# A change to a kernel

A Trainium2 kernel in raw Bass for eight cores. Each change is traced through the code before it is run; then its result is given, and at the end why.

## The inputs

From the reference program:

~~~python
D_MODEL = 1024
BATCH = 8
SEQ = 2048
DEPTH = 1
DEC_BATCH = 128
DEC_SEQ = 1
PAST_LEN = 16384
PAGE_SIZE = 128
D_CONV = D_MODEL
CONV_WIDTH = 31
D_POOL = D_MODEL
POOL_WINDOWS = (2, 4, 8, 16)
POOL_GROUPS = len(POOL_WINDOWS)
POOL_GW = D_POOL // POOL_GROUPS
POOL_MAX = 16
D_FF = ((8 * D_MODEL // 3 + 127) // 128) * 128
N_MOD = 9
D_IN = 2 * D_CONV + D_POOL + 2 * D_MODEL
DN_ALPHA = (2.0 * DEPTH) ** 0.25
DN_BETA = (8.0 * DEPTH) ** -0.25
FFN_RES = 0.5
LN_EPS = 1e-5
kernel_name = "gated_conv_pool_macaron_decoder_step"
def setup_inputs(seed: int = 0) -> dict:
    key = jax.random.key(seed)
    ks = jax.random.split(key, 32)
    f32 = jnp.float32
    def nrm(k, shape, scale):
        return jax.random.normal(k, shape, f32) * scale
    def gain(k, shape):
        return 1.0 + 0.05 * jax.random.normal(k, shape, f32)
    L = DEPTH
    return {
        "x_prompt": nrm(ks[0], (BATCH, SEQ, D_MODEL), 1.0),
        "x_sample": nrm(ks[1], (DEC_BATCH, DEC_SEQ, D_MODEL), 1.0),
        "state_conv": nrm(ks[2], (L, DEC_BATCH, CONV_WIDTH - 1, D_CONV), 0.5),
        "state_pool": nrm(ks[3], (L, DEC_BATCH, POOL_MAX - 1, D_POOL), 1.0),
        "c_prompt": nrm(ks[4], (BATCH, D_MODEL), 1.0),
        "c_sample": nrm(ks[5], (DEC_BATCH, D_MODEL), 1.0),
        "w_ada": nrm(ks[6], (L, D_MODEL, N_MOD * D_MODEL), 0.5 * D_MODEL ** -0.5),
        "b_ada": nrm(ks[7], (L, N_MOD * D_MODEL), 0.01),
        "ffn1_w_in": nrm(ks[8], (L, D_MODEL, 2 * D_FF), D_MODEL ** -0.5),
        "ffn1_w_out": nrm(ks[9], (L, D_FF, D_MODEL), DN_BETA * D_FF ** -0.5),
        "ln1_g": gain(ks[10], (L, D_MODEL)),
        "ln1_b": nrm(ks[11], (L, D_MODEL), 0.02),
        "w_in": nrm(ks[12], (L, D_MODEL, D_IN), D_MODEL ** -0.5),
        "conv_w": nrm(ks[13], (L, CONV_WIDTH, D_CONV), CONV_WIDTH ** -0.5),
        "conv_b": nrm(ks[14], (L, D_CONV), 0.02),
        "conv_ln_g": gain(ks[15], (L, D_CONV)),
        "conv_ln_b": nrm(ks[16], (L, D_CONV), 0.02),
        "w_conv_out": nrm(ks[17], (L, D_CONV, D_MODEL), D_CONV ** -0.5),
        "pool_w": nrm(ks[18], (L, POOL_GROUPS, POOL_GW, POOL_GW), POOL_GW ** -0.5),
        "pool_scale": 1.0 + 0.1 * jax.random.normal(ks[19], (L, D_POOL), f32),
        "w_pool_out": nrm(ks[20], (L, D_POOL, D_MODEL), D_POOL ** -0.5),
        "w_out": nrm(ks[21], (L, D_MODEL, D_MODEL), DN_BETA * D_MODEL ** -0.5),
        "ln2_g": gain(ks[22], (L, D_MODEL)),
        "ln2_b": nrm(ks[23], (L, D_MODEL), 0.02),
        "ffn2_w_in": nrm(ks[24], (L, D_MODEL, 2 * D_FF), D_MODEL ** -0.5),
        "ffn2_w_out": nrm(ks[25], (L, D_FF, D_MODEL), DN_BETA * D_FF ** -0.5),
        "ln3_g": gain(ks[26], (L, D_MODEL)),
        "ln3_b": nrm(ks[27], (L, D_MODEL), 0.02),
    }
~~~

## The kernel

This version passes the check below. Parts that the changes do not touch are left out, as marked.

~~~python
import numpy as np
from contextlib import ExitStack
import concourse.bass as bass
import concourse.mybir as mybir
from concourse.bass_utils import run_bass_kernel_spmd
F32 = mybir.dt.float32
BF16 = mybir.dt.bfloat16
AF = mybir.ActivationFunctionType
ALU = mybir.AluOpType
AX = mybir.AxisListType
D = 1024
KC = 8
DFF = 2816
FC = 22
NP = 1024
# ... lines 16 to 22 left out
NQ = 4
NM = 256
NG = 32
ND = 9
GHAL = 8
# ... lines 28 to 37 left out
        self.W = w
# ... lines 39 to 42 left out
GA = Grp("a", 1044, 348)
# ... lines 44 to 50 left out
        self.met = {}
    def mark(self, *keys, step=1):
        self.n += step
        for k in keys:
            self.at[k] = self.n
        return self.sem, step
    def wait_ge(self, e, key):
        v = self.known.get(key, 0) if not self.known else self.known[key]
        if self.met.get(id(e), 0) < v:
            self.met[id(e)] = v
            e.wait_ge(self.sem, v)
# ... lines 62 to 64 left out
def emit(tables):
# ... lines 66 to 96 left out
    npp_d = dout("npp", [128, KC * NQ * UH])
    gls_d = dout("gls_o", [128, KC * SW])
    ups_d = dout("ups_o", [128, KC * SW])
    ncs_d = dout("ncs", [SW, 29, D])
    nps_d = dout("nps", [SW, 14, D])
    xr_d = {(n, i): dscr("xr%d%s" % (i, n), [KC, 128, g.W], F32)
            for n, g in (("a", GA), ("b", GB)) for i in (1, 2)}
    wp_dr = dscr("wp_dr", [2, 128, SLOT], BF16)
    tp_dr = dscr("tp_dr", [NG, 128, 36 * 32], BF16)
    es = ExitStack()
    with es:
        def sb(name, shape, dt=F32):
            return es.enter_context(nc.sbuf_tensor(name, list(shape), dt))
        ones_bf = sb("ones_bf", [128, 128], BF16)
        bones = sb("bones_sb", [128, 128], BF16)
        mask = sb("mask_sb", [128, 32, 4], BF16)
        cwv = sb("cwv", [128, NG, 36], BF16)
        cpv = sb("cpv", [128, 3, NG])
        pT = sb("pT", [128, 80])
        baT = sb("baT", [128, 72])
        cws = sb("cws", [128, KC, 31])
        modT = sb("modT", [128, 72, 17])
        cin = sb("cin", [128, KC, 17])
        cT = sb("cT", [128, KC, 17], BF16)
        invc = sb("invc_sb", [128, 4, 4, 4])
        epsT = sb("epsT", [128, 2])
        h_t = {"a": sb("hA", [128, KC, GA.W], BF16), "b": sb("hB", [128, KC, GB.W], BF16)}
        VB = sb("VB", [128, KC * GA.W])
        VS = sb("VS", [128, NG * (GHAL + NM)], BF16)
        ring = sb("ring", [128, NSLOT, SLOT], BF16)
        scr = [sb("scr0", [128, GA.W]), sb("scr1", [128, GA.W])]
        XS = sb("XS", [128, 3, GA.W])
        mean_sb = sb("mean_sb", [128, GA.W])
        rstd_sb = sb("rstd_sb", [128, GA.W])
        R = sb("R", [128, 22976], BF16)
        poolw = sb("poolw", [128, 4, 2, 256], BF16)
        ghalo = sb("ghalo", [128, NG, GHAL], BF16)
        uhalo = sb("uhalo", [128, KC, NQ, UH])
        gls = sb("gls", [128, KC, SW])
        ups = sb("ups", [128, KC, SW])
        ctx = sb("ctx", [128, KC, SW])
        mpv = sb("mpv", [128, KC, SW])
        csb = sb("csb", [128, KC, SW])
        sbf = sb("sbf", [128, KC, 2, SW], BF16)
        ncp_sb = sb("ncp_sb", [128, KC, NQ, 8])
        ts = sb("ts", [128, 6, SW])
        ps = es.enter_context(nc.psum_tensor("ps", [128, 8, 512], F32))
        def hid(g, j):
# ... lines 145 to 151 stand in the diff
        tst = VS[:, 0:7 * 1152].rearrange("p (s n) -> p s n", n=1152)
        conv = VB[:, 0:8192].rearrange("p (g n) -> p g n", n=NM)
        sqc = [scr[i // 2][:, (i % 2) * 512:(i % 2) * 512 + 512] for i in range(4)]
        xs_bf = XS[:, :, :].rearrange("p s n -> p (s n)").bitcast(BF16)
        toep = [xs_bf[:, i * 1152:(i + 1) * 1152] for i in range(5)] + [
            poolw[:, :, :, :].rearrange("p a b n -> p (a b n)")[:, 0:1152], cwv[:, :, :].rearrange("p g n -> p (g n)")]
        XV = VB[:, :].rearrange("p (c n) -> p c n", n=GA.W)
        hpre = R[:, 14616:14616 + 8352].rearrange("p (c n) -> p c n", n=GA.W)
        shb = cin[:, :, :].rearrange("p c t -> p (c t)").bitcast(BF16)[:, 0:KC * 17].rearrange("p (c t) -> p c t", t=17)
        pre = [XS[:, i, :] for i in range(3)] + [mean_sb[:, :], rstd_sb[:, :]] + [
            R[:, 8352 + 2088 * i:8352 + 2088 * i + 2088].bitcast(F32) for i in range(3)]
        s1, s2 = mean_sb[:, 0:512], rstd_sb[:, 0:512]
        cms, crs = mean_sb[:, 512:512 + NM], rstd_sb[:, 512:512 + NM]
        rflat = ring[:, :, :].rearrange("p s n -> p (s n)")
        hflat = h_t["a"][:, :, :].rearrange("p c n -> p (c n)")
        tsqv = VS[:, 2816:2816 + KC * 192].rearrange("p (c n) -> p c n", n=192)
        kn = lambda a, n: a.rearrange("p (k n) -> p k n", n=n)
        mslot = [poolw[:, :, :, :].rearrange("p a b n -> p (a b n)").bitcast(F32), mean_sb[:, 0:NP], rstd_sb[:, 0:NP]]
        def wsums(base):
            return [{i: kn(base[:, (i - 1) * 1024:i * 1024], 256) for i in (1, 2, 3, 4)},
                    {1: kn(base[:, 4176:5200], 256), 4: kn(base[:, 5200:6224], 256),
                     2: kn(VS[:, 6264:7288], 256), 3: kn(VS[:, 7288:8312], 256)}]
        wsum = {"f1b": wsums(VS), "f2a": wsums(VS), "f2b": wsums(xs_bf)}
        snap = {"s16": [scr[0][:, 0:522], scr[0][:, 522:1044]], "s167": [scr[1][:, 0:522], scr[1][:, 522:1044]],
                "s1": [poolw[:, :, :, :].rearrange("p a b n -> p (a b n)").bitcast(F32)[:, 0:522],
                         cwv[:, :, :].rearrange("p g n -> p (g n)").bitcast(F32)[:, 0:522]]}
        xsl = XS[:, :, :].rearrange("p s n -> p (s n)")
        class Quad:
            def __init__(self, g, hh, tbufs, other, xb, yb, cb):
                self.H = (NP + SW if g.s else NP) // 2
                self.nh = len(yb)
                self.w = self.H // self.nh
                self.hh, self.xb, self.yb, self.cb = hh, xb, yb, cb
                H, W = self.H, 2 * self.H
                self.W = W
                self.b11, self.b12 = hh[:, 0:4, 0:H], hh[:, 0:4, H:W]
                self.b21, self.b22 = hh[:, 4:8, 0:H], hh[:, 4:8, H:W]
                self.t1, self.t2, self.t4 = [kn(a[:, 0:4 * H], H) for a in tbufs]
                self.t3 = self.b12
                self.first = other[:, 6:8, :].rearrange("p c n -> p (c n)").bitcast(F32)
            def bank(self, banks):
                return ps[:, banks[0]:banks[0] + self.nh, 0:self.w]
            def snap(self, name, u):
                return (self.first if name == "s16" and u == 0 else snap[name][u % 2])[:, 0:self.H]
            def split(self, a):
                return a.rearrange("p (t n) -> p t n", n=self.w)
        thirds = lambda base: [base[:, i * 2088:(i + 1) * 2088] for i in range(3)]
        Q1 = Quad(GB, h_t["b"], [xs_bf[:, 4176:6224], xs_bf[:, 0:2048], xs_bf[:, 2048:4096]], h_t["a"], ([0], [1]), [2], [3])
        QA = Quad(GA, h_t["a"], thirds(xs_bf), h_t["b"], ([0, 1], [2, 3]), [6, 7], [4, 5])
        QB = Quad(GB, h_t["b"], thirds(VS), h_t["a"], ([0], [1]), [2], [3])
        def wblock(v):
            return v[:, 0:4, 0:256], v[:, 4:8, 0:256], v[:, 0:4, 256:512], v[:, 4:8, 256:512]
        def chunk(base, g, c):
            return base[:, c * g.W:(c + 1) * g.W]
        def hp(c):
            return hpre[:, c, :]
        def pb(b, g):
            return ps[:, 3 * b:3 * b + g.nt, 0:g.NB]
        def pbs(b):
            return ps[:, 3 * b + 2, 328:344]
        def P3(ap, g):
            return ap.rearrange("p (t n) -> p t n", n=g.NB)
        def bank(b, g):
            return [(ps[:, 3 * b + i, 0:n], c0, n) for i, (c0, n) in enumerate(g.tiles)]
        def modp(m, c):
            return modT[:, m * 8 + c, 0:1]
        def mods(m, c):
            return modT[:, m * 8 + c, 1:17]
        def pv(name, c):
            i = PV[name] * 8 + c
            return pT[:, i:i + 1]
        def pooled(g, c):
            return pool3[:, c * g.W:(c + 1) * g.W]
# ... lines 225 to 230 stand in the diff
            out = []
            while c0 < c1:
                t, o = divmod(c0, g.NB)
                n = min(c1 - c0, g.NB - o)
                out.append((ps[:, 3 * b + t, o:o + n], c0, n))
                c0 += n
            return out
        def fold_src(half):
            o = FO if half else 0
            return VS[:, o:o + SLOT]
        def fold_dst(n):
            return mean_sb[:, 0:1024].bitcast(BF16)[:, (n % 4) * 512:(n % 4) * 512 + 512]
        sx480 = h_t["b"][:, :, :].rearrange("p c n -> p (c n)")[:, 0:2 * KC * 480].bitcast(F32).rearrange("p (c n) -> p c n", n=480)
        sx240 = VS[:, 0:2 * KC * 240].bitcast(F32).rearrange("p (c n) -> p c n", n=240)
        ADA_AT = {("ma", "b", 2): 11, ("ma", "b", 4): 12, ("ma", "b", 6): 13, ("ma", "a", 0): 14, ("ma", "a", 2): 15,
                  ("mb", "b", 5): 16, ("mb", "a", 1): 17}
        def paced(st, u):
            if u <= DETOUR:
                return 1 if u < (GB if st == "f2a" else GA).nt else 0
            return 2 if u == FC - 1 else 1 - u % 2
        MID_FOLDS = [(), (), (0,), (3,), (6,), (9,), (12,), (15,)]
        FOLDS = [(), (), (1, 2), (4, 5), (7, 8), (10, 11), (13, 14), ()]
        GATE = {2: 0.5 / ALPHA, 5: 0.5 / ALPHA, 8: 0.5 / ALPHA}
        UORD = (6, 0, 4, 2, 7, 1, 5, 3)
        SLAST = {"o1a": "1a", "o1b": "1b", "ma": "2a", "mb": "2b", "o2a": "3a"}
        TPARTS = ((0, 512), (512, 320), (832, 192))
        YSLOTS = [[xsl[:, 0:512], xsl[:, 512:1024]], [xsl[:, 1024:1344], xsl[:, 1344:1664]],
                  [xsl[:, 1664 + 192 * i:1856 + 192 * i] for i in range(7)]]
        signals = {}
        def signal(name):
            if name not in signals:
                signals[name] = Signal(es.enter_context(nc.semaphore(name)), tables.get(name, {}))
            return signals[name]
        P = signal("pe_acc")
        A = signal("act_out")
        V = signal("dve_out")
        def DM(name):
            return signal("d_" + name)
        ring_uses = {}
        ring_known = tables.get("ring_uses", {})
        def rslot(key):
            return ring_known.get(key, 0) % NSLOT
        def wsig(key, h):
            return DM("w%d%d" % (rslot(key), h))
        def wv(key, kn, cw):
            return ring[:, rslot(key), 0:kn * cw].rearrange("p (k n) -> p k n", n=cw)
        def ring_slots(i):
            return [s for s in range(NSLOT) if s * SLOT < (i + 1) * 2816 and i * 2816 < (s + 1) * SLOT]
# ... lines 279 to 302 left out
        def tensor_program(e):
# ... lines 304 to 466 left out
                        p5(u - 1)
                        hook(u - 1)
                        p4(u - 1)
                    if u < FC:
                        p6(u)
                    if u > 0:
                        p3(u - 1)
                    if u < FC:
                        p2(u)
                        p7(u)
            def h_ready(g, ln, k):
                if ln == "0a":
                    (A if k in (1, 4, 6) else V).wait_ge(e, ("h", ln, k))
                else:
                    A.wait_ge(e, ("h", ln, k))
                if g.s:
                    V.wait_ge(e, ("hs", ln, 7 if ln == "0a" else k))
                    V.wait_ge(e, ("hpad", ln))
            def ffn_out(g, st, fin, hook, mid=None):
                for oc in range(KC):
                    key = (st, oc)
                    v = wv(key, FC, 128)
                    take_group(oc % 2, g, V, ("v", st, oc))
                    for k in range(FC):
                        if k % 11 == 0:
                            wsig(key, k // 11).wait_ge(e, key)
                        if oc == 0:
                            V.wait_ge(e, ("hid", fin, k))
                        if mid is not None and k == FC // 2:
                            mid(oc)
                        ins = mmk(bank(oc % 2, g), v[:, k, :], hid(g, k), k, FC)
                        if k == 10:
                            ins.then_inc(*P.mark(("lo", key)))
                    ins.then_inc(*P.mark(("o", st, oc), ("hi", key)))
                    hook(oc)
            def fold_step(n):
                half, c = divmod(n, KC)
                gi, ic = divmod(c, 2)
                src = fold_src(half).rearrange("p (k n) -> p k n", n=512)
                V.wait_ge(e, ("poolw", 2 * gi + 1))
                DM("s_wp%d" % half).wait_ge(e, half)
                take([6 + c % 2], A, ("fold", n))
                e.matmul(ps[:, 6 + c % 2, :], poolw[:, gi, 0, ic * 128:(ic + 1) * 128], src[:, 2 * gi, :],
                         start=True, stop=False)
                e.matmul(ps[:, 6 + c % 2, :], poolw[:, gi, 1, ic * 128:(ic + 1) * 128], src[:, 2 * gi + 1, :],
                         start=False, stop=True).then_inc(*P.mark(("fold", n)))
            def conv_unit(st, u):
                take([6 + u % 2], A, ("csq", st, 2 * u + 1))
# ... lines 515 to 521 stand in the diff
                                       GP[:, gi, GHAL - d:GHAL - d + NM], start=(d == 0), stop=(d == ND - 1))
                ins.then_inc(*P.mark(("conv", st, u)))
            def conv_ln(st):
                V.wait_ge(e, ("cacc", st))
                DM("s_v").wait_ge(e, 0)
                take([6], V, ("cvar", st))
                for t in range(2):
                    ins = e.matmul(ps[:, 6, :], bones[:, :], scb[:, t].rearrange("p a n -> p (a n)"),
                                   start=(t == 0), stop=(t == 1))
                ins.then_inc(*P.mark(("cst", st)))
                yield
                for k in range(NG // 2 + 1):
                    yield
            def sample_conv():
                yield
                V.wait_ge(e, "sbf")
                take([7], V, "sst")
                for c in range(KC):
                    ins = e.matmul(ps[:, 7, 0:32], ones_bf[:, :], sbf[:, c].rearrange("p a n -> p (a n)"),
                                   start=(c == 0), stop=(c == KC - 1))
                ins.then_inc(*P.mark("sst"))
                yield
                yield
            def proj(key, b, g, cc, rhs, before=None, order=None, done=(), free=False):
                v = wv(key, KC, 512)
                order = list(range(KC)) if order is None else list(order)
                for n, k in enumerate(order):
                    wsig(key, k // 4).wait_ge(e, key)
                    if before is not None:
                        before(k)
                    ins = mmk(bank(b, g), v[:, k, cc * 128:(cc + 1) * 128], rhs(k), n, KC)
                    if free and k == 3 and n < KC - 1:
                        ins.then_inc(*P.mark(("lo", key)))
                ins.then_inc(*P.mark(*done, *([("hi", key)] if free else []), *([("lo", key)] if free and order[-1] == 3 else [])))
            def gated(st, g, w_g0, ykey, name, rhs, before, order):
                hh = h_t[g.name]
                for half in range(2):
                    gk, yk = (st, "g%d" % (w_g0 + half)), (st, ykey, half)
                    for cc in range(4):
                        oc = half * 4 + cc
                        take_group(0, g, A, ("tanh", st, name, oc))
                        proj(gk, 0, g, cc, lambda k: hh[:, k, :], done=[("ga", st, name, oc)], free=cc == 3)
                        if oc > 0:
                            bg.step(2)
                        take_group(1, g, V, ("gm", st, name, oc))
                        proj(yk, 1, g, cc, rhs, before, order, [("gy", st, name, oc)], cc == 3)
                        if (st, name, oc) in ADA_AT:
                            ada(ADA_AT[st, name, oc], direct=xs_bf[:, 0:SLOT])
                        bg.step(2 if oc else 3)
            def mixer(st, g, ln):
# ... lines 572 to 584 left out
                for i, c in enumerate(UORD):
# ... lines 586 to 603 left out
                gated(st, g, 8, "po", "b", lambda c: pooled(g, c), pooled_ready, UORD)
                bg.drain()
                gated(st, g, 6, "co", "a", lambda c: chunk(VS, g, c), silu_ready, None)
                for oc in range(KC):
                    take_group(oc % 2, g, V, ("v", st, oc))
                    proj((st, "o", oc // 4), oc % 2, g, oc % 4, lambda c: pooled(g, c),
# ... lines 610 to 677 left out
        def scalar_program(e):
# ... lines 679 to 786 left out
            def conv_ln(st, g):
# ... lines 788 to 796 left out
                for k in range(NG // 2 + 1):
                    u = k - 1
                    if u >= 0:
                        c = u // 2
                        for t in range(2):
                            gi = 2 * u + t
                            V.wait_ge(e, ("cn", st, u))
                            if gi == 0:
# ... lines 805 to 807 left out
                            act(slst[:, c % 4, gi % 4, :], conv[:, gi, :], AF.Silu, ("cs", st, gi),
                                bias=cpv[:, 2, gi:gi + 1], scale=cpv[:, 1, gi:gi + 1])
# ... lines 810 to 835 left out
            def mixer(st, g, behind, other):
# ... lines 837 to 847 left out
                def conv_unit(u):
# ... lines 849 to 859 left out
                    for t in range(2):
                        gi = 2 * u + t
                        pc = ps[:, 6 + u % 2, t * NM:(t + 1) * NM]
                        act(conv[:, gi, :], pc, AF.Identity, ("cv", st, gi), bias=cpv[:, 0, gi:gi + 1])
                        act(sq[:, t * NM:(t + 1) * NM], pc, AF.Square, ("csq", st, gi), bias=cpv[:, 0, gi:gi + 1])
                for i, c in enumerate(UORD):
# ... lines 866 to 868 left out
                    if i >= 2:
                        V.wait_ge(e, ("pl", st, UORD[i - 2]))
# ... lines 871 to 875 left out
                    if g.s:
                        for q in range(NQ):
# ... lines 878 to 992 left out
        def vector_program(e):
# ... lines 994 to 1127 left out
            def sums(g, st, name, oc, r0, n):
# ... lines 1129 to 1131 left out
                for i in range(2):
# ... lines 1133 to 1143 left out
                    last = oc == KC - 1
                    tt(hh[:, i, r0:r0 + n] if last else acc, first, a, ALU.add, ("ls" if i else "la", st, oc),
                       *([("sum", name)] if i and last else []))
# ... lines 1147 to 1194 left out
            def build_toep(gi):
                o = tst[:, gi % 7, :]
                DM("s_w").wait_ge(e, 1)
                if gi >= 7:
                    DM("tw%d" % (gi % 7)).wait_ge(e, gi - 7)
                tt(o.rearrange("p (d c q) -> p d c q", d=ND, q=4), mask[:, :, :].unsqueeze(1).to_broadcast([128, ND, 32, 4]),
                   cwv[:, gi, :].rearrange("p (d q) -> p d q", q=4).unsqueeze(2).to_broadcast([128, ND, 32, 4]),
                   ALU.mult, ("toep", gi))
# ... lines 1203 to 1229 left out
                yield
                b2 = lambda a: a.unsqueeze(1).to_broadcast([128, 2, NM])
                for k in range(NG // 2 + 1):
                    if k < NG // 2:
                        cu = conv[:, 2 * k:2 * k + 2, :]
                        tt(cu, cu, b2(cms), ALU.subtract, ("cc", st, k))
                        A.wait_ge(e, ("crstd", st))
                        V.wait_ge(e, ("cc", st, k))
                        tt(cu, cu, b2(crs), ALU.mult, ("cn", st, k))
                    yield
            def sample_conv():
                stt(csb[:, :, :], gls[:, :, :], 1.0, cws[:, :, 30:31].to_broadcast([128, KC, SW]), ALU.mult, ALU.mult, "sc0")
                V.wait_ge(e, "sc0")
                tt(csb[:, :, :], csb[:, :, :], ctx[:, :, :], ALU.add, "sc1")
                V.wait_ge(e, "sc1")
                cpy(sbf[:, :, 0, :], csb[:, :, :], "sc2")
                tt(sbf[:, :, 1, :], csb[:, :, :], csb[:, :, :], ALU.mult, "sbf")
                yield
                t0, t1 = ts[:, 0, :], ts[:, 1, :]
                so = ps[:, 7, 0:32]
                P.wait_ge(e, "sst")
                cpy(t0, so[:, 0:16], "st0")
                V.wait_ge(e, "st0")
                tt(t1, t0, t0, ALU.mult, "st1")
                V.wait_ge(e, "st1")
                tt(t1, so[:, 16:32], t1, ALU.subtract, "svar", ("sst"))
                yield
                b3 = lambda t: t.unsqueeze(1).to_broadcast([128, KC, SW])
                p3 = lambda nm: pT[:, PV[nm] * 8:PV[nm] * 8 + 8].unsqueeze(2).to_broadcast([128, KC, SW])
                cs = csb[:, :, :]
                V.wait_ge(e, "sbf")
                tt(cs, cs, b3(t0), ALU.subtract, "sc3")
                A.wait_ge(e, "srstd")
                V.wait_ge(e, "sc3")
                tt(cs, cs, b3(t1), ALU.mult, "sc4")
                V.wait_ge(e, "sc4")
                tt(cs, cs, p3("cln_g"), ALU.mult, "sc5")
                V.wait_ge(e, "sc5")
                tt(cs, cs, p3("cln_b"), ALU.add, "scn")
                yield
            def conv_sums(st, u):
                if u == 0:
                    return
                cu = lambda w: conv[:, 2 * w:2 * w + 2, :].rearrange("p t n -> p (t n)")
                l2 = lambda a: a.rearrange("p (t n) -> p t n", t=2)
                last = u == NG // 2 - 1
                A.wait_ge(e, ("csq", st, 2 * u + 1))
# ... lines 1277 to 1285 stand in the diff
                gi = c // 2
                w = POOL_W[gi]
                b = i % 2
                first = st == "ma"
                U, Pp, Q = UPQ[:, 3 * b], UPQ[:, 3 * b + 1], UPQ[:, 3 * b + 2]
# ... lines 1291 to 1296 stand in the diff
                    V.wait_ge(e, "uh0")
                if w == 2:
                    tt(pl4[:, 1:4], U[:, 0:3, UH:UR], U[:, 1:4, UH:UR], ALU.subtract, ("pl0", st, c))
                    tt(pl4[:, 0], U[:, 3, UH - 1:UR - 1], U[:, 0, UH:UR], ALU.subtract, ("pl1", st, c), ("pl", st, c))
                    if first:
                        V.wait_ge(e, ("pl1", st, c))
                        mset(pl4[:, 0, 0:1], 0.0, ("pl", st, c))
                    if g.s:
                        V.wait_ge(e, ("sps", c))
                        tt(pl[:, NP:NP + SW], mpv[:, c, :], ups[:, c, :], ALU.subtract, ("pl", st, c))
                    return
                tt(Pp[:, 1:4, 2:UR], U[:, 1:4, 2:UR], U[:, 0:3, 2:UR], ALU.add, ("p2a", st, c))
                tt(Pp[:, 0, 2:UR], U[:, 0, 2:UR], U[:, 3, 1:UR - 1], ALU.add, ("p2", st, c))
                V.wait_ge(e, ("p2", st, c))
                tt(Q[:, 2:4, 3:UR], Pp[:, 2:4, 3:UR], Pp[:, 0:2, 3:UR], ALU.add, ("p4a", st, c))
                tt(Q[:, 0:2, 3:UR], Pp[:, 0:2, 3:UR], Pp[:, 2:4, 2:UR - 1], ALU.add, ("p4", st, c))
                V.wait_ge(e, ("p4", st, c))
                Sb = Q
                if w >= 8:
                    tt(Pp[:, :, 4:UR], Q[:, :, 4:UR], Q[:, :, 3:UR - 1], ALU.add, ("p8", st, c))
                    V.wait_ge(e, ("p8", st, c))
                    Sb = Pp
                if w >= 16:
                    tt(Q[:, :, UH:UR], Pp[:, :, UH:UR], Pp[:, :, UH - 2:UR - 2], ALU.add, ("p16", st, c))
                    V.wait_ge(e, ("p16", st, c))
                    Sb = Q
                stt(pl4, Sb[:, :, UH:UR], 1.0 / w, U[:, :, UH:UR], ALU.mult, ALU.subtract, ("pl2", st, c), ("pl", st, c))
                if first:
                    t16 = ts[:, 2, :].rearrange("p (q m) -> p q m", q=4)
                    DM("s_k").wait_ge(e, 2)
                    if i > 0:
                        V.wait_ge(e, ("pl", st, UORD[i - 1]))
                    tt(t16, Sb[:, :, UH:UH + 4], invc[:, gi], ALU.mult, ("t16", c))
                    V.wait_ge(e, ("t16", c))
                    V.wait_ge(e, ("pl2", st, c))
                    tt(pl4[:, :, 0:4], t16, U[:, :, UH:UH + 4], ALU.subtract, ("pl", st, c))
                if g.s:
                    V.wait_ge(e, ("sps", c))
                    stt(pl[:, NP:NP + SW], ups[:, c, :], 1.0 / w - 1.0, mpv[:, c, :], ALU.mult, ALU.add, ("pl", st, c))
            def gated(st, g, name):
                for oc in range(KC):
                    if oc > 0:
                        bg.step(2)
                    z = scr[oc % 2][:, 0:g.W]
                    m1 = m1_of(g, oc)
                    A.wait_ge(e, ("tanh", st, name, oc))
                    P.wait_ge(e, ("gy", st, name, oc))
                    if name == "b":
                        if oc >= 5:
                            A.wait_ge(e, ("cs", st, min(NG - 1, (oc + 1) * g.W // NM)))
                        V.wait_ge(e, ("pl", st, UORD[7]))
                        stt(P3(m1, g), P3(z, g), 1.0, pb(1, g), ALU.add, ALU.mult, ("gm", st, name, oc), ("gz", st, name, oc))
                    else:
                        stt(P3(z, g), P3(z, g), 1.0, pb(1, g), ALU.add, ALU.mult, ("gm", st, name, oc))
                        V.wait_ge(e, ("gm", st, name, oc))
                        V.wait_ge(e, ("gm", st, "b", oc))
                        tt(pooled(g, oc), z, m1, ALU.add, ("mg", st, oc), ("gz", st, name, oc))
                        if st == "mb" and 3 <= oc <= 6:
                            if oc == 3:
                                P.wait_ge(e, ("ada", 17))
                                for c in range(KC):
                                    A.wait_ge(e, ("h", "2a", c))
                                    V.wait_ge(e, ("hs", "2a", c))
                                V.wait_ge(e, ("hpad", "2a"))
                            token_sum(QA, "f2a", oc - 2)
                    if (st, name, oc) in ADA_AT:
                        ada(ADA_AT[st, name, oc])
                    bg.step(2 if oc else 3)
            def mixer(st, g, name, xsig):
                if st == "ma":
                    P.wait_ge(e, ("fold", 15))
                    mset(GP[:, :, 0:GHAL], 0.0, ("ghal", st))
                else:
                    P.wait_ge(e, ("gy", "ma", "a", 7))
                    cpy(GP[:, :, 0:GHAL], ghalo[:, :, :], ("ghal", st))
                for c in range(KC):
# ... lines 1373 to 1383 stand in the diff
                           z[:, 0:n1].rearrange("p (t n) -> p t n", n=g.NB), ALU.mult, ("glu0", st, c))
                        tt(s_[:, n1:NP], ps[:, 5, 0:NP - n1], z[:, n1:NP], ALU.mult, ("glus", st, c))
                        tt(gls[:, c, :], pbs(1), z[:, NP:NP + SW], ALU.mult, ("glu", st, c))
                    else:
                        tt(P3(s_, g), pb(1, g), P3(z, g), ALU.mult, ("glus", st, c))
                        tt(ncp_sb[:, c, :, :], pb(1, g).rearrange("p t (q n) -> p (t q) n", n=NM)[:, :, NM - 8:NM],
                           z.rearrange("p (q n) -> p q n", n=NM)[:, :, NM - 8:NM], ALU.mult, ("glu", st, c))
                    bg.step(1)
                bg.drain()
                if st == "ma":
                    for b in range(2):
                        mset(UPQ[:, 3 * b, :, 0:UH], 0.0, "uh0")
                for i, c in enumerate(UORD):
                    pool_sums(st, g, i, c)
                    if i > 0:
                        conv_sums(st, 2 * i - 2)
                        conv_sums(st, 2 * i - 1)
                conv_sums(st, NG // 2 - 2)
# ... lines 1402 to 1408 stand in the diff
                    bg.add(sample_conv())
                gated(st, g, "b")
                bg.drain()
                gated(st, g, "a")
                for oc in range(KC):
                    DM("xi%d" % (oc % 3)).wait_ge(e, (st, oc))
                    if oc == 0:
                        A.wait_ge(e, ("cs", st, NG - 1))
                        V.wait_ge(e, ("mg", st, 7))
                    resid(g, st, name, oc, 5, XS[:, oc % 3, 0:g.W] if g.s else mslot[oc % 3], False)
                    if st == "mb" and oc == 4:
                        P.wait_ge(e, ("gy", "mb", "a", 7))
                        weight_sum("f2a", 0, 3, 2, 1, 4)
            mset(ones_bf[:, :], 1.0 / D, "ones")
            mset(epsT[:, 0:1], EPS, "eps")
            mset(epsT[:, 1:2], EPS_DN, "eps")
            mset(h_t["a"][:, :, NP + SW:GA.W], 0.0, ("hpad", "0a"))
            DM("s_p").wait_ge(e, 1)
            for m, f in GATE.items():
                tmul(baT[:, m * 8:(m + 1) * 8], baT[:, m * 8:(m + 1) * 8], f, ("ba", m))
            mset(hpre[:, :, NP + SW:GA.W], 0.0, "hprepad")
            ada(2)
            scaled(0, 4)
            ada(3)
            scaled(4, 8)
            keep(0)
            keep(1)
            keep(2)
            ada(0)
            ada(1)
            mod_wait(e, (0, 0), (0, 4))
            A.wait_ge(e, "cT")
            cpy(shb, modT[:, 0:8, :], "shb")
            for c in (0, 2, 3, 5, 7):
                mod_wait(e, (0, c), (1, c))
                DM("s_x%d" % c).wait_ge(e, 0)
                tsc(h_t["a"][:, c, 0:NP], chunk(VB, GA, c)[:, 0:NP], modp(1, c), modp(0, c), ALU.mult, ALU.add, ("h", "0a", c))
            tt(ctx[:, :, :], XV[:, :, NP:NP + SW], modT[:, 8:16, 1:17], ALU.mult, ("hst", "0a"))
            V.wait_ge(e, ("hst", "0a"))
            tt(h_t["a"][:, :, NP:NP + SW], ctx[:, :, :], modT[:, 0:8, 1:17], ALU.add, ("hs", "0a", 7))
            P.wait_ge(e, ("shift", 1))
            p6 = ps[:, 6, 0:136].rearrange("p (i t) -> p i t", t=17)
            cpy(csb[:, :, :], p6[:, :, 1:17], "shift0")
            cpy(mpv[:, :, 0:1], p6[:, :, 0:1], "shift1")
            keep(3)
            def hook_f1a(j):
                if j < 8:
                    finish_early(j - 4)
# ... lines 1457 to 1506 left out
            mset(R[:, 0:FC * GA.W].rearrange("p (j n) -> p j n", n=GA.W)[:, :, NP + SW:GA.W], 0.0, "hidpad")
# ... lines 1508 to 1680 left out
        def sync_program(e):
            bg = Steps()
            def ln(g, name, mod, dst, tiles):
                r0, rn = tiles[0][0], sum(n for _, n in tiles)
                for i in range(len(tiles)):
                    yield
                for k in range(KC + 2):
                    c = k - 1
                    if 0 <= c < KC:
                        v = chunk(VB, g, c)[:, r0:r0 + rn]
                        A.wait_ge(e, ("lnb", name, c))
                        if mod is None:
                            nn = min(rn, (NP + SW if g.s else NP) - r0)
                            e.dma_start(out=dst[c][:, r0:r0 + nn], in_=v[:, 0:nn]).then_inc(*DM("yo%d" % c).mark((name, c), step=16))
                        else:
                            if g.s:
                                pass
                            e.dma_start(out=dst[c], in_=v).then_inc(*DM("xo%d" % c).mark((name, c), step=16))
                    yield
            def feed(st, src, name, n, c):
                if c >= KC:
                    return
                if c >= 3:
                    V.wait_ge(e, ("v", st, c - 3))
                elif st == "o2a":
                    P.wait_ge(e, ("p", "f2a", FC - 1, 3))
                elif st == "ma":
                    P.wait_ge(e, ("ada", 15))
                elif st == "mb":
                    if c == 0:
                        P.wait_ge(e, ("conv", "mb", NG // 2 - 1))
                    else:
                        V.wait_ge(e, ("cn", "mb", NG // 2 - 1))
                if name is not None:
                    DM("xo%d" % c).wait_ge(e, (name, c))
                e.dma_start(out=mslot[c % 3] if st == "mb" else XS[:, c % 3, 0:n], in_=src[c]).then_inc(*DM("xi%d" % (c % 3)).mark((st, c), step=16))
            def tload(st, gi):
                if gi >= NG:
                    return
                if gi >= NTOEP:
                    P.wait_ge(e, ("conv", st, (gi - NTOEP) // 2))
                DM("tw%d" % (gi % 7)).wait_ge(e, gi)
                e.dma_start(out=toep[gi % NTOEP], in_=tp_dr[gi]).then_inc(*DM("tl%d" % (gi % NTOEP)).mark((st, gi), step=16))
            def mixer(st, g, prev, x1):
                P.wait_ge(e, ("fold", 15))
                V.wait_ge(e, ("toep", NG - 1))
                V.wait_ge(e, ("v", prev, 7))
                for c in range(KC):
                    if c > 0:
                        bg.step(1)
                    V.wait_ge(e, ("glus", st, c))
# ... lines 1732 to 1739 stand in the diff
                bg.drain()
                for u in range(NG // 2):
                    tload(st, 2 * u + NTOEP)
                    tload(st, 2 * u + NTOEP + 1)
                def siluln(c):
                    d_ = chunk(VS, g, c)[:, 0:NP]
                    A.wait_ge(e, ("cs", st, 4 * c + 3))
                    P.wait_ge(e, ("conv", st, NG // 2 - 1))
                    if st == "ma":
                        V.wait_ge(e, "ghalo")
                    for i in range(4):
                        e.dma_start(out=d_[32 * i:32 * i + 32, :].rearrange("c (q m) -> c q m", q=NQ),
                                    in_=slst[:, c % 4, i, :]).then_inc(*DM("sw%d" % (c % 4)).mark((st, c), step=16))
                for c in range(KC):
                    siluln(c)
                for c in range(3):
                    feed(st, x1, prev_ln(st), g.W, c)
                for c in range(3, KC):
                    feed(st, x1, prev_ln(st), g.W, c)
            def prev_ln(st):
                return {"ma": "1a", "mb": "1b"}[st]
            e.dma_start(out=cin[:, :, :], in_=c_all.rearrange("p (c t) -> p c t", t=17)).then_inc(*DM("s_c").mark(0, step=16))
            e.dma_start(out=baT[:, :], in_=ba_d[:, :]).then_inc(*DM("s_p").mark(0, step=16))
            e.dma_start(out=pT[:, :], in_=pv_d[:, :]).then_inc(*DM("s_p").mark(1, step=16))
            for i in range(0, KC, 2):
                e.dma_start(out=chunk(VB, GA, i), in_=x_d["a"][i]).then_inc(*DM("s_x%d" % i).mark(0, step=16))
            e.dma_start(out=cws[:, :, :], in_=cws_d.rearrange("p (c k) -> p c k", k=31)).then_inc(*DM("s_k").mark(0, step=16))
            e.dma_start(out=cpv[:, :, :], in_=cpv_d.rearrange("p (r g) -> p r g", g=NG)).then_inc(*DM("s_k").mark(1, step=16))
            e.dma_start(out=invc[:, :, :, :], in_=invc_d.rearrange("p (g q m) -> p g q m", g=4, q=4)).then_inc(*DM("s_k").mark(2, step=16))
            for gi in range(NG):
                V.wait_ge(e, ("toep", gi))
                if gi == 1:
                    e.dma_start(out=sx480, in_=sconvT.rearrange("c p n -> p c n")).then_inc(*DM("sx480").mark(0, step=16))
                e.dma_start(out=tp_dr[gi], in_=tst[:, gi % 7, :]).then_inc(*DM("tw%d" % (gi % 7)).mark(gi, step=16))
            for c in range(KC):
                if c < 2:
                    V.wait_ge(e, ("fe", 2))
                    A.wait_ge(e, ("fez", 2))
                else:
                    A.wait_ge(e, ("h", "0b", c - 2))
                e.dma_start(out=XS[:, c % 2, 0:GB.W], in_=x_d["b"][c]).then_inc(*DM("xi%d" % (c % 2)).mark(("0b", c), step=16))
                if c == 1:
                    for gi in range(NG - 7, NG):
                        DM("tw%d" % (gi % 7)).wait_ge(e, gi)
                    e.dma_start(out=sx240, in_=spoolT.rearrange("c p n -> p c n")).then_inc(*DM("sx240").mark(0, step=16))
            bg.add(ln(GA, "1a", 3, xr_d["a", 1], GA.tiles))
            for j in range(FC):
                bg.step(1)
# ... lines 1788 to 1886 left out
def make_in_maps(x_prompt, x_sample, state_conv, state_pool, c_prompt, c_sample,
# ... lines 1888 to 1922 left out
    for i in range(8):
        m = dict(shared)
        xg = xp[i].reshape(2, NM, NQ, KC, 128).transpose(0, 3, 4, 2, 1).reshape(2, KC, 128, NP)
# ... lines 1926 to 1939 left out
def kernel(**inputs):
# ... lines 1941 to 1945 left out
    R = res.results
    yp, ys, ncp, npp, ncs, nps = [], [], [], [], [], []
    for i in range(8):
        r = R[i]
        ya, yb = r["y_a"], r["y_b"]
        yg = np.stack([ya[:, :, 0:NP], yb], axis=0).reshape(2, KC, 128, NQ, NM)
        yp.append(yg.transpose(0, 4, 3, 1, 2).reshape(2 * NP, D))
        ys.append(ya[:, :, NP:NP + SW].reshape(D, SW).T[:, None, :])
        t = r["ncp"].reshape(128, KC, NQ, 8).transpose(3, 2, 1, 0).reshape(32, D)
        ncp.append(t[2:])
        t = r["npp"].reshape(128, KC, NQ, UH).transpose(3, 2, 1, 0).reshape(4 * UH, D)
# ... lines 1957 to 1964 left out
~~~

## The check

Each version is built for the chip and then run in the instruction-level simulator with its race detector on. The run must end, and the outputs must be finite and agree with the reference within bounds. A version can fail by a data race, a semaphore race, a deadlock, NaN or inf, wrong values, a read of memory that it has not written, or a refusal by the build. The simulator fills memory that was never written with NaN and refuses most reads of bytes that still belong to an earlier tile.

## Change 1, to the kernel above

~~~diff
--- before.py
+++ after.py
@@ -145,7 +145,6 @@
             return R[:, j * g.W:(j + 1) * g.W]
         pool3 = R[:, 0:8352]
         UPQ = R[:, 8352:8352 + 12576].bitcast(F32).rearrange("p (b q n) -> p b q n", b=6, q=NQ)
-        glst = R[:, 20928:22976].rearrange("p (s n) -> p s n", s=2)
         scb = R[:, 20928:21952].rearrange("p (t a n) -> p t a n", t=2, a=2)
         slst = R[:, 18848:22944].rearrange("p (s g n) -> p s g n", s=4, g=4)
         GP = VS[:, :].rearrange("p (g n) -> p g n", n=GHAL + NM)
@@ -225,6 +224,8 @@
         def lnsum(g, i, r0, n):
             hh = h_t[g.name]
             return hh[:, 2 + 2 * i:4 + 2 * i, :].rearrange("p c n -> p (c n)").bitcast(F32)[:, r0:r0 + n]
+        def staged(g, c):
+            return pooled(g, UORD[c])[:, 0:NP]
         def m1_of(g, oc):
             return R[:, 8352 + oc * 2088:8352 + oc * 2088 + 2 * g.W].bitcast(F32) if oc < 5 else chunk(VB, g, oc)
         def pieces(b, g, c0, c1):
@@ -515,7 +516,7 @@
                 for t in range(2):
                     gi = 2 * u + t
                     DM("tl%d" % (gi % NTOEP)).wait_ge(e, (st, gi))
-                    DM("gr%d" % (gi // 4 % 2)).wait_ge(e, (st, gi // 4))
+                    DM("gr%d" % (gi // 4)).wait_ge(e, (st, gi // 4))
                     V.wait_ge(e, ("ghal", st))
                     for d in range(ND):
                         ins = e.matmul(ps[:, 6 + u % 2, t * NM:(t + 1) * NM], toep[gi % NTOEP][:, d * 128:(d + 1) * 128],
@@ -1277,9 +1278,6 @@
                 for i, (acc, cur, z0) in enumerate(((s1, cu(u), cu(0)), (s2, sqc[u % 4], sqc[0]))):
                     if u > 1:
                         V.wait_ge(e, ("ca", st, u - 1, i))
-                    if last:
-                        DM("gr0").wait_ge(e, (st, 6))
-                        DM("gr1").wait_ge(e, (st, 7))
                     tt(scb[:, :, i, :] if last else l2(acc), l2(z0 if u == 1 else acc), l2(cur), ALU.add,
                        ("ca", st, u, i), *([("cacc", st)] if last and i else []))
             def pool_sums(st, g, i, c):
@@ -1291,6 +1289,7 @@
                 pl = pooled(g, c)
                 pl4 = pl[:, 0:NP].rearrange("p (q n) -> p q n", n=NM)
                 A.wait_ge(e, ("U", st, i))
+                DM("gr%d" % i).wait_ge(e, (st, i))
                 if i >= 2:
                     V.wait_ge(e, ("pl", st, UORD[i - 2]))
                 if first:
@@ -1373,11 +1372,9 @@
                     if c > 0:
                         bg.step(1)
                     z = scr[c % 2][:, 0:g.W]
-                    s_ = glst[:, c % 2, :]
+                    s_ = staged(g, c)
                     P.wait_ge(e, ("gl", st, c))
                     A.wait_ge(e, ("z", st, c))
-                    if c >= 2:
-                        DM("gr%d" % (c % 2)).wait_ge(e, (st, c - 2))
                     if g.s:
                         n1 = 2 * g.NB
                         tt(s_[:, 0:n1].rearrange("p (t n) -> p t n", n=g.NB), ps[:, 3:5, 0:g.NB],
@@ -1402,7 +1399,7 @@
                 conv_sums(st, NG // 2 - 1)
                 if st == "ma":
                     for c in range(KC):
-                        DM("gr%d" % (c % 2)).wait_ge(e, (st, c))
+                        DM("gr%d" % c).wait_ge(e, (st, c))
                     cpy(ghalo[:, :, :], GP[:, :, NM:NM + GHAL], "ghalo")
                 bg.add(conv_ln(st))
                 if g.s:
@@ -1732,8 +1729,8 @@
                     if c == 0 and st == "mb":
                         P.wait_ge(e, ("gy", "ma", "a", 7))
                     for i in range(4):
-                        e.dma_start(out=GP[:, 4 * c + i, GHAL:], in_=glst[32 * i:32 * i + 32, c % 2, :].rearrange(
-                            "c (q m) -> c q m", q=NQ)).then_inc(*DM("gr%d" % (c % 2)).mark((st, c), step=16))
+                        e.dma_start(out=GP[:, 4 * c + i, GHAL:], in_=staged(g, c)[32 * i:32 * i + 32, :].rearrange(
+                            "c (q m) -> c q m", q=NQ)).then_inc(*DM("gr%d" % c).mark((st, c), step=16))
                     if c < NTOEP:
                         tload(st, c)
                     bg.step(1)
~~~

### Trace

1. The hunks, in order.
- `glst` (R columns 20928:22976, two slots) is deleted; `scb` and `slst` keep their columns.
- `staged(g, c)` is new: `pooled(g, UORD[c])[:, 0:NP]`, inside R 0:8352.
- PE `conv_unit` waits on `gr%d` of `gi // 4` (0..7), where it was `gi // 4 % 2`.
- `conv_sums` loses its two waits on gr0 and gr1 before the last `scb` write.
- `pool_sums` gains `DM("gr%d" % i).wait_ge(e, (st, i))`.
- The glu loop writes `staged(g, c)` and loses the wait for `c - 2`.
- The `ghalo` copy waits on all eight `gr%d`.
- The sync DMAs read `staged(g, c)` and increment `gr%d` of c.

2. Shapes and legality. For "ma", W = 1044, so `pooled(g, k)` starts at column 1044k, byte 2088k, and staged covers 1024 of the 1044 columns. With `n1` = 696 the writes are 0:696 and 696:1024, as wide as the old slot. For "mb" the unsplit write `P3(s_, g)` has 1024 columns, matched with `P3(z, g)`. Each product has one PSUM input, `ps[...]`, and one SBUF input in `scr`, with an SBUF bf16 output: legal on VectorE. The DMA source is `[32*i:32*i+32, :]` split as `c (q m)`; partitions come from dim 0 and later steps stay in the row. The form is the one the old slot view had after `c % 2` was taken, so the element count is again 32 × 1024.

3. Does the pool result overwrite staged data before the DMA has read it? UORD = (6, 0, 4, 2, 7, 1, 5, 3). Trip c = 0 stages chunk 6; `pool_sums` trip i = 0 runs with c = UORD[0] = 6 and writes `pl = pooled(g, 6)`. A middle trip, i = 3, has chunk 2, staged by glu trip 3. The last, i = 7, has chunk 3, staged by trip 7. The added wait names `gr%d` of i and key (st, i), which the sync program marks for exactly that trip. It stands ahead of every write to `pl4` and `pl`, including the w == 2 branch. The four DMAs mark step 16 each and the key keeps the last mark, so gr0 must reach 64 in "ma" and 128 in "mb". The Trainium skill's DMA page says that only the full count means the data has landed; 64 is the full count of the four. That closes the write-after-read.

4. Does a glu write for one c touch another c's staged chunk? UORD is a permutation of 0..7, so the eight chunks are disjoint. No slot is reused within one pass, which is what makes the removed `c - 2` wait unnecessary for `s_`.

5. Who uses R 0:8352 when glu now writes it, earlier than pool did? In "ma" the earlier contents are `hid(g, j)`, read by PE in `ffn_out`. The glu write follows `P.wait_ge(e, ("gl", st, c))`. The TensorE page says matmuls start and complete in program order, so a later projection's completion covers earlier `hid` reads. The old slot also lay over `hid` 20 and 21 of a 1024-wide group and leaned on the same wait. `pre` starts at 8352, `m1_of` at 8352, `hpre` at 14616, UPQ at 8352: none reaches below 8352.

6. The same for "mb". Chunks of "ma" hold the merged values, read by PE as `lambda c: pooled(g, c)` in the o projection. VectorE's own mixer for "ma" ends in `resid` for oc 0..7; its body is left out. Even without it, ("gl", "mb", 0) is a PE mark that follows the "ma" o projection if the two mixers are called in turn on PE; those calls lie in left-out lines. The printed `P.wait_ge(e, ("gy", "ma", "a", 7))` in VectorE's "mb" branch agrees with that sequence. The write has a PE completion ahead of it either way.

7. Removed waits in `conv_sums`. They protected the glst readers, those of gr0 being the ones under `scb` (20928:21952). glst no longer exists, so no gr DMA reads those columns. Did the waits also cover anything else? They told VectorE that gr 6 and 7 had landed; `pool_sums` i = 6 and 7 now say so before the last `conv_sums`. Earlier owners of the `scb` columns are `hid` in "ma" and `slst` of "ma" in "mb". The `hid` reads precede ("gl", "ma", 0) on PE. The `slst` reads by the sw DMAs feed VS, which PE reads in the "co" projection, and VectorE waits on gy of ("ma", "a", 7) before "mb" starts. No dependence is lost.

8. Removed `c - 2` wait, other effects. Between the glu loop and pool, VectorE runs only bg steps. The old wait at trip c gave nothing about DMAs c - 1 and c, so bg work could not have relied on it for those. `ghalo` reads GP after its loop waits on gr0..gr7, each at key ("ma", c); every DMA into GP is covered.

9. Semaphore race? Before, one semaphore carried c = 0, 2, 4, 6, and the `c - 2` wait kept two trips from being in flight together. Now each semaphore carries one trip per pass. Its "mb" increments follow `V.wait_ge(e, ("glus", "mb", c))`, and VectorE reaches that only after its own "ma" waits and after ("gl", "mb", c) on PE, which PE issues after its "ma" conv waits. An "ma" wait can be met only by the "ma" four.

10. PE index. u = 0 has gi 0, 1, so gr0; u = 7 has gi 14, 15, so gr3; u = 15 has gi 30, 31, so gr7. The DMA c writes GP groups 4c..4c+3: consistent.

11. Deadlock? `pool_sums` i now needs gr i. Sync reaches DMA i after `("glus", st, i)`, all eight of which VectorE has marked by then, plus sync bg steps that wait on `("lnb", name, c)` from ScalarE. `tload(st, c)` for c < 7 skips the conv wait. VectorE has run `bg.drain()` before pool, so its share of the LN is issued. In the passing code `conv_sums(st, 2i - 1)` already waited through csq 4i - 1 for gr(i - 1), so the need moves one trip earlier. gr7 asks at most 14 bg steps, and the LN generator has 12 or 13 yields, so gr6 already needed almost all of them. In the printed lines ScalarE's U for i waits only on pl of UORD[i - 2]. No cycle appears in the printed lines; ScalarE's own drain point is left out.

12. Resources. R does not grow; six semaphores are added, and the total cannot be formed from the printed names. Any left-out use of glst cannot be judged.

13. Weighing. The riskiest new access is the pool write over staged data; `DM("gr%d" % i).wait_ge(e, (st, i))` closes it, with matching UORD indices. The earlier write into the pooled region is closed by the `gl` wait. The remaining doubt lies in unseen lines. The forecast is that the check passes.

Verdict before the run: it passes the check (chance of passing: 88 in 100).

### Result

The version passed the check. It also gave the right result on a Trainium2 chip.

## Why change 1 passed

A near version failed with a semaphore race:

~~~text
SemaphoreRace: DVE (I-13180) waits for semaphore $116 d_gr0 >= 64, which can be met by SP (I-15688) (incremented it to 16), SP (I-15689) (incremented it to 32), SP (I-15690) (incremented it to 48), SP (I-15691) (incremented it to 64) and also by SP (I-15740) (incremented it to 208), SP (I-15741) (incremented it to 224), SP (I-15742) (incremented it to 240), SP (I-15743) (incremented it to 256): on hardware the wait may pass after either.
~~~

From that version to this one (the hunks that bear on the fault; 3 others are left out):

~~~diff
--- before.py
+++ after.py
@@ -517,5 +517,5 @@
                     gi = 2 * u + t
                     DM("tl%d" % (gi % NTOEP)).wait_ge(e, (st, gi))
-                    DM("gr%d" % (gi // 4 % 2)).wait_ge(e, (st, gi // 4))
+                    DM("gr%d" % (gi // 4)).wait_ge(e, (st, gi // 4))
                     V.wait_ge(e, ("ghal", st))
                     for d in range(ND):
@@ -1293,7 +1290,5 @@
                 pl4 = pl[:, 0:NP].rearrange("p (q n) -> p q n", n=NM)
                 A.wait_ge(e, ("U", st, i))
-                for n in range(KC):
-                    if UORD[n] in (c, c - 1, c + 1):
-                        DM("gr%d" % (n % 2)).wait_ge(e, (st, n))
+                DM("gr%d" % i).wait_ge(e, (st, i))
                 if i >= 2:
                     V.wait_ge(e, ("pl", st, UORD[i - 2]))
@@ -1405,5 +1400,5 @@
                 if st == "ma":
                     for c in range(KC):
-                        DM("gr%d" % (c % 2)).wait_ge(e, (st, c))
+                        DM("gr%d" % c).wait_ge(e, (st, c))
                     cpy(ghalo[:, :, :], GP[:, :, NM:NM + GHAL], "ghalo")
                 bg.add(conv_ln(st))
@@ -1735,6 +1730,6 @@
                         P.wait_ge(e, ("gy", "ma", "a", 7))
                     for i in range(4):
-                        e.dma_start(out=GP[:, 4 * c + i, GHAL:], in_=staged(c)[32 * i:32 * i + 32, :].rearrange(
-                            "c (q m) -> c q m", q=NQ)).then_inc(*DM("gr%d" % (c % 2)).mark((st, c), step=16))
+                        e.dma_start(out=GP[:, 4 * c + i, GHAL:], in_=staged(g, c)[32 * i:32 * i + 32, :].rearrange(
+                            "c (q m) -> c q m", q=NQ)).then_inc(*DM("gr%d" % c).mark((st, c), step=16))
                     if c < NTOEP:
                         tload(st, c)
~~~

The easiest place to break was the counting of the staged DMAs. The glu loop no longer waits for trip `c - 2`, so all eight trips of a pass can be in flight at once.

In the near version `DM("gr%d" % (c % 2)).mark((st, c), step=16)` put c = 0, 2, 4 and 6 on d_gr0. Four DMAs of 16 each gave 64 per trip: the first trip ended at 64 and c = 6 took 208 to 256. The message names those two sets as able to meet one DVE wait for 64. I-13180 is likely the first `gr` wait in `pool_sums`, where c = 6 and n = 0.

The rule is in the message and on the Trainium skill's DMA page: DMAs in flight on one semaphore can fill each other's count. A trip needs its own semaphore when a wait on another trip does not count its increments and they are ordered neither after that wait nor after the increments that the wait counts.

Here `DM("gr%d" % c)` gives each trip its own semaphore. gr0 holds only c = 0, reaching 64 in "ma" and 128 in "mb". The "mb" increments wait for `("glus", st, c)`, which VectorE marks after its "ma" waits. `DM("gr%d" % i).wait_ge(e, (st, i))` then names exactly the trip that staged `pooled(g, UORD[i])`, ahead of the overwrite.

The starting kernel shared gr0 safely because its `c - 2` wait ordered the trips.

The trace in hindsight. The forecast was right. Step 9 decided it, giving each trip its own semaphore, and step 3 matched the wait to the overwritten chunk. Step 8 is false where it says: "Between the glu loop and pool, VectorE runs only bg steps". For "ma" two `mset(UPQ[:, 3 * b, :, 0:UH], 0.0, "uh0")` also run there. They touch UPQ, from R column 8352 up, outside the staged 0:8352, so the conclusion stands. Step 6 on the order of the mixers, step 11 on ScalarE's drain point and on U waiting "only" on pl (parts of that loop are not printed), and step 12 on unseen uses of glst and the semaphore total rested on left-out lines. The pass shows that none of these led to a fault in the built program and the simulated run, and the chip run gave the right result.

To carry over. When a wait that kept two DMA trips on one semaphore apart is removed, check that each trip that can now be in flight has its own semaphore, or that every increment which a wait does not count is ordered after that wait or after the increments it counts, and that every waiter names its trip's semaphore and key.
